# A change to a kernel

A Trainium2 kernel in Tile. Each change is traced through the code before it is run; then its result is given, and at the end why.

## The inputs

From the reference program:

~~~python
D_MODEL = 2048
BATCH = 1
SEQ = 256
DEPTH = 1
DEC_BATCH = 1
DEC_SEQ = 256
PAST_LEN = 128
D_MIX = D_MODEL
W_RG = D_MIX // 2
RG_BLOCKS = 4
RG_BS = W_RG // RG_BLOCKS
RG_C = 8.0
CONV_W = 4
CONV_LEFT = 2
GLA_HEADS = 4
GLA_DV = (D_MIX - W_RG) // GLA_HEADS
GLA_DK = GLA_DV // 2
GK_RANK = 16
GATE_NORM = 16.0
CHUNK = 64
D_FF = 4 * D_MODEL
EPS = 1e-6
QK_W = GLA_HEADS * GLA_DK
V_W = GLA_HEADS * GLA_DV
P_IN = 2 * W_RG + 2 * QK_W + 2 * V_W + 2 * GK_RANK
kernel_name = 'hymba_style_rglru_gla_encoder'
_drawn_inputs = setup_inputs
def setup_inputs(seed: int = 0) -> dict:
    key = jax.random.key(seed)
    ks = jax.random.split(key, 32)
    f32 = jnp.float32
    def nrm(k, shape, scale):
        return scale * jax.random.normal(k, shape, f32)
    def gain(k, n):
        return 1.0 + 0.05 * jax.random.normal(k, (DEPTH, n), f32)
    def lam(k):
        u = jax.random.uniform(k, (DEPTH, W_RG), f32, 0.9, 0.999)
        sg = u ** (1.0 / RG_C)
        return jnp.log(sg) - jnp.log1p(-sg)
    return {
        'x_prompt': jax.random.normal(ks[0], (BATCH, SEQ, D_MODEL), f32),
        'x_sample': jax.random.normal(ks[1], (DEC_BATCH, DEC_SEQ, D_MODEL), f32),
        'norm_mix_pre': gain(ks[2], D_MODEL),
        'w_in': nrm(ks[3], (DEPTH, D_MODEL, P_IN), D_MODEL ** -0.5),
        'rg_conv_w': nrm(ks[4], (DEPTH, CONV_W, W_RG), CONV_W ** -0.5),
        'rg_conv_b': nrm(ks[5], (DEPTH, W_RG), 0.02),
        'rg_a_w_fwd': nrm(ks[6], (DEPTH, RG_BLOCKS, RG_BS, RG_BS), RG_BS ** -0.5),
        'rg_a_b_fwd': nrm(ks[7], (DEPTH, W_RG), 0.02),
        'rg_i_w_fwd': nrm(ks[8], (DEPTH, RG_BLOCKS, RG_BS, RG_BS), RG_BS ** -0.5),
        'rg_i_b_fwd': nrm(ks[9], (DEPTH, W_RG), 0.02),
        'rg_lambda_fwd': lam(ks[10]),
        'rg_a_w_bwd': nrm(ks[11], (DEPTH, RG_BLOCKS, RG_BS, RG_BS), RG_BS ** -0.5),
        'rg_a_b_bwd': nrm(ks[12], (DEPTH, W_RG), 0.02),
        'rg_i_w_bwd': nrm(ks[13], (DEPTH, RG_BLOCKS, RG_BS, RG_BS), RG_BS ** -0.5),
        'rg_i_b_bwd': nrm(ks[14], (DEPTH, W_RG), 0.02),
        'rg_lambda_bwd': lam(ks[15]),
        'gla_gk_w_fwd': nrm(ks[16], (DEPTH, GK_RANK, QK_W), GK_RANK ** -0.5),
        'gla_gk_b_fwd': nrm(ks[17], (DEPTH, QK_W), 0.1),
        'gla_gk_w_bwd': nrm(ks[18], (DEPTH, GK_RANK, QK_W), GK_RANK ** -0.5),
        'gla_gk_b_bwd': nrm(ks[19], (DEPTH, QK_W), 0.1),
        'gla_norm': gain(ks[20], GLA_DV),
        'w_out': nrm(ks[21], (DEPTH, D_MIX, D_MODEL), D_MIX ** -0.5),
        'norm_mix_post': gain(ks[22], D_MODEL),
        'norm_ffn_pre': gain(ks[23], D_MODEL),
        'w_up': nrm(ks[24], (DEPTH, D_MODEL, D_FF), D_MODEL ** -0.5),
        'w_down': nrm(ks[25], (DEPTH, D_FF, D_MODEL), D_FF ** -0.5),
        'norm_ffn_post': gain(ks[26], D_MODEL),
    }
def setup_inputs(seed=0):
    import zlib
    import numpy as np
    out = dict(_drawn_inputs(seed))
    spreads = {}
    factors = {'rg_a_b_fwd': 40.523,
     'rg_i_b_fwd': 23.885,
     'rg_a_b_bwd': 42.371,
     'rg_i_b_bwd': 21.993,
     'gla_gk_b_fwd': 3.536,
     'gla_gk_b_bwd': 3.623}
    for name, (base, spread) in spreads.items():
        noise = np.random.default_rng([zlib.crc32(name.encode()), seed]).standard_normal(out[name].shape)
        drawn = base * np.exp(spread * noise) if base else spread * noise
        out[name] = __import__('jax').numpy.asarray(drawn.astype(out[name].dtype))
    for name, factor in factors.items():
        out[name] = (out[name] * factor).astype(out[name].dtype)
    return out
~~~

## The kernel

This version passes the check below.

~~~python
from collections import deque
from contextlib import ExitStack
import concourse.bass as bass
import concourse.tile as tile
from concourse import mybir
from concourse._compat import with_exitstack
from concourse.masks import make_identity
F32 = mybir.dt.float32
F32R = mybir.dt.float32r
I32 = mybir.dt.int32
AF = mybir.ActivationFunctionType
ALU = mybir.AluOpType
PSUM = bass.MemoryType.PSUM
DRAM = bass.MemoryType.DRAM
P = 128
D = 2048
KD = D // P
TOK = 512
SEQ = 256
NT = TOK // P
H = 4
DK = 128
DV = 256
CH = 64
RANK = 16
FF = 4 * D
NG = 8
GF = FF // P // NG
EPS = 1e-6
VC = 352
C_CONVW = 0
C_CONVB = 32
C_AF, C_IF, C_AB, C_IB = 40, 48, 56, 64
C_LAM = 72
C_GKF, C_GKB = 88, 92
C_GN = 96
NVEC = 98
class Item:
    def __init__(self, src, n, mm, pre=None, post=None):
        self.src, self.n, self.mm, self.pre, self.post = src, n, mm, pre, post
@with_exitstack
def hymba_kernel(ctx: ExitStack, tc: tile.TileContext, x, wz, wv, wg, wo, wu, wd, vec, gkw, nw, out):
    nc = tc.nc
    act, dve, pe, pool = nc.scalar, nc.vector, nc.tensor, nc.gpsimd
    const = ctx.enter_context(tc.tile_pool(name="const", bufs=1))
    ring = ctx.enter_context(tc.tile_pool(name="ring", bufs=3))
    actp = ctx.enter_context(tc.tile_pool(name="actp", bufs=1))
    mrp = ctx.enter_context(tc.tile_pool(name="mrp", bufs=1))
    psp = ctx.enter_context(tc.tile_pool(name="psp", bufs=1, space=PSUM))
    drp = ctx.enter_context(tc.tile_pool(name="drp", bufs=1, space=DRAM))
    ctx.enter_context(tc.manual_schedule())
    def bank(i):
        return psp.tile([P, 512], F32, tag=f"b{i}", name=f"b{i}")
    items = []
    raws, splits = {}, {}
    state = {"dma": 0, "split": 0}
    def issue_dma(upto):
        while state["dma"] <= upto and state["dma"] < len(items):
            i = state["dma"]
            r = ring.tile([P, 1024], F32, tag="raw", name="raw")
            nc.sync.dma_start(out=r[:, :items[i].n], in_=items[i].src)
            raws[i] = r
            state["dma"] += 1
    def issue_split(upto):
        while state["split"] <= upto and state["split"] < len(items):
            i = state["split"]
            n = items[i].n
            r = raws.pop(i)
            hi = ring.tile([P, 1024], F32R, tag="whi", name="whi")
            lo = ring.tile([P, 1024], F32R, tag="wlo", name="wlo")
            act.copy(hi[:, :n], r[:, :n])
            dve.tensor_tensor(out=lo[:, :n], in0=r[:, :n], in1=hi[:, :n].bitcast(F32), op=ALU.subtract)
            splits[i] = (hi, lo)
            state["split"] += 1
    queues = [deque(), deque()]
    def pop():
        for q in queues:
            if q:
                q.popleft()()
    vecs = const.tile([P, NVEC], F32, name="vecs")
    gkw_sb = const.tile([48, 512], F32, name="gkw_sb")
    ident = const.tile([P, P], F32, name="ident")
    ones = const.tile([P, P], F32, name="ones")
    maskf = const.tile([P, P], I32, name="maskf")
    maskb = const.tile([P, P], I32, name="maskb")
    smask = const.tile([P, 520], F32, name="smask")
    nsp = const.tile([P, 32], F32, name="nsp")
    lrT = const.tile([48, TOK], F32, name="lrT")
    stat = const.tile([P, 48], F32, name="stat")
    half = const.tile([P, 1], F32, name="half")
    mr = mrp.tile([P, KD, TOK], F32, tag="mr", name="mr")
    def mr_row(t):
        return mr[:, 4 * t:4 * t + 4, :].rearrange("p a b -> p (a b)")
    for t in range(NT):
        nc.sync.dma_start(out=mr_row(t), in_=x[t * P:(t + 1) * P, :])
    actH = actp.tile([P, KD, TOK], F32R, tag="actH", name="actH")
    actL = actp.tile([P, KD, TOK], F32R, tag="actL", name="actL")
    def rstd_of(dst, src, n):
        pool.tensor_scalar(out=dst, in0=src, scalar1=1.0 / n, scalar2=EPS, op0=ALU.mult, op1=ALU.add)
        pool.tensor_tensor(out=dst, in0=dst, in1=half, op=ALU.pow)
    def split_T(h, t, j, b):
        ps = bank(b)
        for i in range(4):
            k = 4 * j + i
            pe.transpose(out=ps[:, i * P:(i + 1) * P], in_=h[:, k * P:(k + 1) * P], identity=ident)
        v = ps.rearrange("p (a b) -> p a b", b=P)
        hi = actH[:, 4 * j:4 * j + 4, t * P:(t + 1) * P]
        lo = actL[:, 4 * j:4 * j + 4, t * P:(t + 1) * P]
        act.copy(hi, v)
        dve.tensor_tensor(out=lo, in0=v, in1=hi.bitcast(F32), op=ALU.subtract)
    p1 = {}
    vs = {}
    def triple(ps, a, b, first, last):
        (ah, al), (bh, bl) = a, b
        pe.matmul(ps, lhsT=ah, rhs=bh, start=first, stop=False)
        pe.matmul(ps, lhsT=ah, rhs=bl, start=False, stop=False)
        pe.matmul(ps, lhsT=al, rhs=bh, start=False, stop=last)
    def v_mm(c, kp):
        def mm(hi, lo):
            if kp == 0:
                p1["vps"] = [bank(4 * (c % 2) + t) for t in range(NT)]
            for t in range(NT):
                ps = p1["vps"][t]
                for kk in range(2):
                    k = 2 * kp + kk
                    sl = slice(t * P, (t + 1) * P)
                    triple(ps[:, :VC], (actH[:, k, sl], actL[:, k, sl]),
                           (hi[:, kk * VC:(kk + 1) * VC], lo[:, kk * VC:(kk + 1) * VC]),
                           kp == 0 and kk == 0, kp == 7 and kk == 1)
        return mm
    def v_post(c):
        def post():
            v = p1["v"]
            for t in range(NT):
                ps = p1["vps"][t]
                if c == 0:
                    dve.tensor_copy(p1["lr"][:, t, :], ps[:, 0:48])
                    act.copy(v[:, t, 0:16], ps[:, 16:32])
                    act.copy(v[:, t, 16:VC - 32], ps[:, 48:VC])
                else:
                    o = c * VC - 32
                    (act.copy if t % 2 else dve.tensor_copy)(v[:, t, o:o + VC], ps[:, :VC])
            if c == 0:
                queues[0].append(lr_transpose)
                queues[0].append(lr_evac)
        return post
    def lr_transpose():
        p1["lrps"] = bank(4)
        for t in range(NT):
            pe.transpose(out=p1["lrps"][:48, t * P:(t + 1) * P], in_=p1["lr"][:, t, :], identity=ident)
    def lr_evac():
        act.copy(lrT, p1["lrps"][:48, :])
    for c in range(3):
        for kp in range(8):
            items.append(Item(wv[c, kp], 2 * VC, v_mm(c, kp), None, v_post(c) if kp == 7 else None))
    items[0].pre = lambda: open_p1()
    rot = {"n": 0}
    MAINB = [0, 1, 6, 7]
    def main_bank():
        b = bank(MAINB[rot["n"] % 4])
        rot["n"] += 1
        return b
    def zT_items(f, evac):
        st = {}
        def mk(hf):
            def mm(hi, lo):
                if hf == 0:
                    st["ps"] = main_bank()
                for kk in range(8):
                    k = 8 * hf + kk
                    sl = slice(kk * P, (kk + 1) * P)
                    triple(st["ps"], (hi[:, sl], lo[:, sl]), (actH[:, k, :], actL[:, k, :]), k == 0, k == 15)
            return mm
        items.append(Item(wz[f, 0], 1024, mk(0)))
        items.append(Item(wz[f, 1], 1024, mk(1), None, lambda: evac(st["ps"])))
    def wk(tag, dt=F32, shape=(P, TOK)):
        return p1["pool"].tile(list(shape), dt, tag=tag, name=tag)
    gd = {}
    def q_evac(h):
        def f(ps):
            q = wk("q")
            act.activation(q, ps, AF.Copy, scale=DK ** -0.5)
            gd["q", h] = q
        return f
    def k_evac(h):
        def f(ps):
            k = wk("k")
            dve.tensor_copy(k, ps)
            gd["k", h] = k
            steps = gla_steps(h)
            overlap(steps)
        return f
    def overlap(steps):
        pend = list(queues[0])
        keep = max(len(pend) - 2, 0)
        tail = pend[keep:]
        merged = []
        for n, step in enumerate(steps):
            if n < len(tail):
                merged.append(lambda a=tail[n], b=step: (a(), b()))
            else:
                merged.append(step)
        queues[0].clear()
        queues[0].extend(pend[:keep] + merged)
    def rev(t, lo, hi):
        return t[:, lo:hi][:, ::-1]
    def gla_steps(h):
        s = {}
        mA = mr[:, 8 + 2 * h, :]
        mB = mr[:, 9 + 2 * h, :]
        hv = slice(h * DV, (h + 1) * DV)
        v = p1["v"]
        def lg(d, b):
            ps = bank(b)
            pe.matmul(ps, lhsT=gkw_sb[32 * d:32 * d + RANK, h * DK:(h + 1) * DK],
                      rhs=lrT[32 * d:32 * d + RANK, :], start=True, stop=True)
            s["lg", d] = ps
        def decays(d):
            ps = s["lg", d]
            bias = vecs[:, (C_GKF, C_GKB)[d] + h:(C_GKF, C_GKB)[d] + h + 1]
            t1, t2, t3 = wk("t1"), wk("t2"), wk("t3")
            act.activation(t2, ps, AF.Abs, bias=bias)
            act.activation(t2, t2, AF.Exp, scale=-1.0)
            act.activation(t2, t2, AF.Ln, bias=1.0)
            dve.tensor_scalar(out=t1, in0=ps, scalar1=bias, scalar2=0.0, op0=ALU.add, op1=ALU.min)
            dve.tensor_tensor(out=t1, in0=t1, in1=t2, op=ALU.subtract)
            if d == 0:
                dve.tensor_tensor_scan(out=t3, data0=smask[:, 0:TOK], data1=t1, initial=0.0,
                                       op0=ALU.mult, op1=ALU.add)
            else:
                dve.tensor_tensor_scan(out=rev(t3, 0, TOK), data0=rev(smask, 1, TOK + 1), data1=rev(t1, 0, TOK),
                                       initial=0.0, op0=ALU.mult, op1=ALU.add)
            c3 = t3.rearrange("p (c i) -> p c i", i=CH)
            last = c3[:, :, CH - 1:CH] if d == 0 else c3[:, :, 0:1]
            dve.tensor_tensor(out=t2.rearrange("p (c i) -> p c i", i=CH), in0=last.to_broadcast([P, 8, CH]),
                              in1=c3, op=ALU.subtract)
            qe, ke, ks = wk(f"qe{d}"), wk(f"ke{d}"), wk(f"ks{d}")
            dec = p1["dec"].tile([P, 8], F32, tag=f"dec{d}", name=f"dec{d}")
            act.activation(qe, t3, AF.Exp, scale=1.0 / 16)
            act.activation(ke, t3, AF.Exp, scale=-1.0 / 16)
            act.activation(ks, t2, AF.Exp, scale=1.0 / 16)
            act.activation(dec, last.rearrange("p a b -> p (a b)"), AF.Exp, scale=1.0 / 16)
            q, k = gd["q", h], gd["k", h]
            dve.tensor_tensor(out=qe, in0=qe, in1=q, op=ALU.mult)
            dve.tensor_tensor(out=ke, in0=ke, in1=k, op=ALU.mult)
            dve.tensor_tensor(out=ks, in0=ks, in1=k, op=ALU.mult)
            s["qe", d], s["ke", d], s["ks", d], s["dec", d] = qe, ke, ks, dec
        def attn(d, b):
            ps = bank(b)
            for t in range(NT):
                sl = slice(t * P, (t + 1) * P)
                pe.matmul(ps[:, sl], lhsT=s["ke", d][:, sl], rhs=s["qe", d][:, sl], start=True, stop=True)
            s["at", d] = ps
        def select(d):
            dst = (mA, mB)[d]
            pool.memset(dst, 0.0)
            m = (maskf, maskb)[d]
            for t in range(NT):
                sl = slice(t * P, (t + 1) * P)
                dve.copy_predicated(out=dst[:, sl], mask=m, data=s["at", d][:, sl])
            if d == 1:
                dve.tensor_tensor(out=mA, in0=mA, in1=mB, op=ALU.add)
        def ksT(d, b):
            ps = bank(b)
            for t in range(NT):
                sl = slice(t * P, (t + 1) * P)
                pe.transpose(out=ps[:, sl], in_=s["ks", d][:, sl], identity=ident)
            s["ktps", d] = ps
        def ksT_evac(d):
            kt = wk(f"ke{d}")
            act.copy(kt, s["ktps", d])
            s["kt", d] = kt
        def kv(d, c, b):
            ps = bank(b)
            r0 = (c % 2) * CH
            for sq in range(2):
                t = 2 * sq + c // 2
                pe.matmul(ps[:, sq * DV:(sq + 1) * DV], lhsT=s["kt", d][r0:r0 + CH, t * P:(t + 1) * P],
                          rhs=v[r0:r0 + CH, t, hv], start=True, stop=True)
            s["kv", d, c] = ps
        order = {0: [0, 1, 2], 1: [3, 2, 1]}
        home = {(0, 0): "ks0", (0, 1): "t1", (0, 2): "t2", (1, 0): "ks1", (1, 1): "t3", (1, 2): None}
        def state_up(d, n):
            c = order[d][n]
            nxt = c + 1 if d == 0 else c - 1
            tg = home[d, n]
            S = mB if tg is None else wk(tg)
            ps = s["kv", d, c]
            if n == 0:
                dve.tensor_copy(S, ps)
            else:
                prev = s["S", d, c]
                for sq in range(2):
                    sl = slice(sq * DV, (sq + 1) * DV)
                    dve.scalar_tensor_tensor(out=S[:, sl], in0=prev[:, sl],
                                             scalar=s["dec", d][:, 4 * sq + c:4 * sq + c + 1],
                                             in1=ps[:, sl], op0=ALU.mult, op1=ALU.add)
            s["S", d, nxt] = S
        def o_intra(m, b):
            ps = bank(b)
            s["o", m] = ps
            vv = slice(h * DV + m * P, h * DV + (m + 1) * P)
            for t in range(NT):
                sl = slice(t * P, (t + 1) * P)
                pe.matmul(ps[:, sl], lhsT=v[:, t, vv], rhs=mA[:, sl], start=(t == 0), stop=False)
        def o_inter(d, m):
            ps = s["o", m]
            cs = (1, 2, 3) if d == 0 else (0, 1, 2)
            for c in cs:
                for sq in range(2):
                    o = sq * DV + m * P
                    sl = slice(sq * SEQ + c * CH, sq * SEQ + (c + 1) * CH)
                    pe.matmul(ps[:, sl], lhsT=s["S", d, c][:, o:o + P], rhs=s["qe", d][:, sl],
                              start=False, stop=(d == 1 and c == cs[-1] and sq == 1))
        def s0():
            lg(0, 2)
            lg(1, 3)
        def s1():
            decays(0)
        def s2():
            decays(1)
            attn(0, 4)
            ksT(0, 5)
        def s3():
            select(0)
            ksT_evac(0)
            attn(1, 2)
            ksT(1, 3)
        def s4():
            select(1)
            ksT_evac(1)
            kv(0, 0, 4)
            kv(0, 1, 5)
        def s5():
            state_up(0, 0)
            state_up(0, 1)
            kv(0, 2, 2)
            kv(1, 3, 3)
        def s6():
            state_up(0, 2)
            state_up(1, 0)
            kv(1, 2, 4)
            kv(1, 1, 5)
        def s7():
            state_up(1, 1)
            state_up(1, 2)
            for m in range(2):
                o_intra(m, 2 + m)
                o_inter(0, m)
        def s8():
            for m in range(2):
                o_inter(1, m)
        def s9():
            for m in range(2):
                dst = (mA, mB)[m]
                act.copy(dst, s["o", m])
                sq = wk(f"ke{m}")
                act.activation(sq, s["o", m], AF.Square)
                s["sq", m] = sq
        def s10():
            ps = bank(4)
            for m in range(2):
                pe.matmul(ps, lhsT=ones, rhs=s["sq", m], start=(m == 0), stop=(m == 1))
            s["ss"] = ps
        def s11():
            r = wk("rs")
            act.activation(r, s["ss"], AF.Ln, scale=1.0 / DV, bias=stat[:, 47:48])
            act.activation(r, r, AF.Exp, scale=-0.5)
            for m in range(2):
                dst = (mA, mB)[m]
                dve.scalar_tensor_tensor(out=dst, in0=dst, scalar=vecs[:, C_GN + m:C_GN + m + 1], in1=r,
                                         op0=ALU.mult, op1=ALU.mult)
            gd["done", h] = True
        return [s0, s1, s2, s3, s4, s5, s6, s7, s8, s9, s10, s11]
    rg = {}
    def rx_evac(ft):
        n, m = divmod(ft, 2)
        def f(ps):
            xp = p1["xp"]
            act.copy(xp[:, :, 2:2 + SEQ], ps.rearrange("p (s t) -> p s t", s=2))
            xc = wk(f"xc{m}")
            x3 = xc.rearrange("p (s t) -> p s t", s=2)
            dve.tensor_scalar(out=x3, in0=xp[:, :, 0:SEQ], scalar1=vecs[:, C_CONVW + ft:C_CONVW + ft + 1],
                              scalar2=vecs[:, C_CONVB + ft:C_CONVB + ft + 1], op0=ALU.mult, op1=ALU.add)
            for j in range(1, 4):
                c = C_CONVW + 8 * j + ft
                dve.scalar_tensor_tensor(out=x3, in0=xp[:, :, j:j + SEQ], scalar=vecs[:, c:c + 1], in1=x3,
                                         op0=ALU.mult, op1=ALU.add)
            if m == 0:
                rg["xch"] = wk("xch", F32R, (P, 2, TOK))
                rg["xcl"] = wk("xcl", F32R, (P, 2, TOK))
            act.copy(rg["xch"][:, m, :], xc)
            dve.tensor_tensor(out=rg["xcl"][:, m, :], in0=xc, in1=rg["xch"][:, m, :].bitcast(F32), op=ALU.subtract)
            rg["xc", m] = xc
        return f
    def gate_item(ft):
        n, m = divmod(ft, 2)
        s = {}
        cols = (C_AF, C_IF, C_AB, C_IB)
        def mm(hi, lo):
            for g in range(4):
                ps = main_bank()
                for kt in range(2):
                    sl = slice((2 * g + kt) * P, (2 * g + kt + 1) * P)
                    triple(ps, (hi[:, sl], lo[:, sl]), (rg["xch"][:, kt, :], rg["xcl"][:, kt, :]), kt == 0, kt == 1)
                s["ps", g] = ps
        def post():
            for g in range(4):
                o = wk(f"g{g}")
                act.activation(o, s["ps", g], AF.Sigmoid, bias=vecs[:, cols[g] + ft:cols[g] + ft + 1])
                s["g", g] = o
            s["T", 0], s["T", 1] = mr[:, ft, :], wk("T")
            for d in range(2):
                act.activation(s["T", d], s["g", 2 * d], AF.Tanh, scale=nsp[:, 16 + 8 * d + ft:17 + 8 * d + ft])
            queues[1].extend([r1, r2])
        def r1():
            for d in range(2):
                act.activation(s["g", 2 * d], s["g", 2 * d], AF.Exp, scale=nsp[:, 8 * d + ft:8 * d + ft + 1])
            for d in range(2):
                act.activation(s["T", d], s["T", d], AF.Sqrt)
            xc = rg["xc", m]
            for d in range(2):
                dve.tensor_tensor(out=s["g", 2 * d + 1], in0=s["g", 2 * d + 1], in1=xc, op=ALU.mult)
        def r2():
            for d in range(2):
                a, i, T = s["g", 2 * d], s["g", 2 * d + 1], s["T", d]
                dve.scalar_tensor_tensor(out=T, in0=a, scalar=1.0, in1=T, op0=ALU.add, op1=ALU.mult)
                dve.tensor_tensor(out=i, in0=i, in1=T, op=ALU.mult)
                for sq in range(2):
                    lo, hi = sq * SEQ, (sq + 1) * SEQ
                    w = (lambda t: t[:, lo:hi]) if d == 0 else (lambda t: rev(t, lo, hi))
                    dve.tensor_tensor_scan(out=w(T), data0=w(a), data1=w(i), initial=0.0, op0=ALU.mult, op1=ALU.add)
            dve.tensor_tensor(out=mr[:, ft, :], in0=s["T", 0], in1=s["T", 1], op=ALU.add)
            rg["done", ft] = True
        items.append(Item(wg[ft], 1024, mm, None, post))
    def g_evac(j):
        def f(ps):
            assert gd.get(("done", j // 2))
            t = wk("q")
            act.activation(t, ps, AF.Sigmoid)
            dve.tensor_tensor(out=t, in0=t, in1=ps, op=ALU.mult)
            dve.tensor_tensor(out=mr[:, 8 + j, :], in0=mr[:, 8 + j, :], in1=t, op=ALU.mult)
        return f
    def gate_evac(j):
        def f(ps):
            assert rg.get(("done", j))
            t, u = wk("k"), wk("q")
            act.activation(t, ps, AF.Square)
            dve.tensor_scalar(out=t, in0=t, scalar1=0.044715, scalar2=1.0, op0=ALU.mult, op1=ALU.add)
            dve.tensor_tensor(out=t, in0=t, in1=ps, op=ALU.mult)
            act.activation(u, t, AF.Tanh, scale=0.7978845608028654)
            dve.scalar_tensor_tensor(out=u, in0=u, scalar=1.0, in1=ps, op0=ALU.add, op1=ALU.mult)
            dve.scalar_tensor_tensor(out=mr[:, j, :], in0=mr[:, j, :], scalar=0.5, in1=u, op0=ALU.mult, op1=ALU.mult)
        return f
    for n in range(4):
        zT_items(n, q_evac(n))
        if n:
            gate_item(2 * n - 2)
        zT_items(4 + n, k_evac(n))
        if n:
            gate_item(2 * n - 1)
        zT_items(8 + 2 * n, rx_evac(2 * n))
        zT_items(9 + 2 * n, rx_evac(2 * n + 1))
    for j in range(8):
        zT_items(24 + j, g_evac(j))
        if j < 2:
            gate_item(6 + j)
    for j in range(8):
        zT_items(16 + j, gate_evac(j))
    def open_p1():
        st = ExitStack()
        p1["stack"] = st
        p1["pool"] = st.enter_context(tc.tile_pool(name="p1", bufs=1))
        p1["dec"] = st.enter_context(tc.tile_pool(name="decp", bufs=1))
        p1["v"] = wk("v", F32, (P, NT, H * DV))
        p1["lr"] = wk("lr", F32, (P, NT, 48))
        p1["xp"] = wk("xp", F32, (P, 2, SEQ + 3))
        pool.memset(p1["xp"][:, :, 0:2], 0.0)
        pool.memset(p1["xp"][:, :, SEQ + 2:SEQ + 3], 0.0)
    p2 = {}
    KPO = [4, 5, 6, 7, 0, 1, 2, 3]
    def mix_split(kp, s):
        sl = slice(s * 256, (s + 1) * 256)
        ks = slice(2 * kp, 2 * kp + 2)
        act.copy(actH[:, ks, sl], mr[:, ks, sl])
        dve.tensor_tensor(out=actL[:, ks, sl], in0=mr[:, ks, sl], in1=actH[:, ks, sl].bitcast(F32), op=ALU.subtract)
    def open_p2():
        while queues[0] or queues[1]:
            pop()
        p1["stack"].close()
        p2["f"] = ctx.enter_context(tc.tile_pool(name="fp", bufs=1))
        p2["pool"] = ctx.enter_context(tc.tile_pool(name="p2", bufs=2))
        p2["wpost"] = p2["f"].tile([P, D], F32, tag="wpost", name="wpost")
        nc.sync.dma_start(out=p2["wpost"], in_=nw[1:2, :].to_broadcast([P, D]))
    def g2_mm(s, c, j, kp):
        def mm(hi, lo):
            if j == 0:
                b0 = 2 * (c % 2)
                p2["ps"] = [bank(b0), bank(b0 + 1)]
            for i in range(2):
                t = 2 * s + i
                sl = slice(t * P, (t + 1) * P)
                for kk in range(2):
                    k = 2 * kp + kk
                    triple(p2["ps"][i], (actH[:, k, sl], actL[:, k, sl]),
                           (hi[:, kk * 512:(kk + 1) * 512], lo[:, kk * 512:(kk + 1) * 512]),
                           j == 0 and kk == 0, j == 7 and kk == 1)
        return mm
    def g2_pre(s, c, j):
        def pre():
            if s == 0 and c == 0:
                if j == 0:
                    open_p2()
                    mix_split(KPO[0], 0)
                if j < 7:
                    mix_split(KPO[j + 1], 0)
            if s == 0 and c == 1:
                mix_split(KPO[j], 1)
            if c == 0 and j == 0:
                p2["mw"] = [p2["pool"].tile([P, D], F32, tag=f"mw{i}", name=f"mw{i}", bufs=1) for i in range(2)]
            if s == 0 and c == 2 and j == 0:
                nc.sync.dma_start(out=mr_row(0), in_=x[0:P, :])
                nc.sync.dma_start(out=mr_row(1), in_=x[P:2 * P, :])
                nc.sync.dma_start(out=mr_row(3), in_=nw[2:3, :].to_broadcast([P, D]))
        return pre
    def g2_post(s, c):
        def post():
            for i in range(2):
                t = 2 * s + i
                ps = p2["ps"][i]
                sl = slice(c * 512, (c + 1) * 512)
                dve.tensor_tensor(out=p2["mw"][i][:, sl], in0=ps, in1=p2["wpost"][:, sl], op=ALU.mult)
                jk = p2["pool"].tile([P, 512], F32, tag="jk", name="jk")
                act.activation(jk, ps, AF.Square, accum_out=stat[:, 4 + 4 * t + c:5 + 4 * t + c])
                if c == 3:
                    queues[0].extend(tail_steps(t, p2["mw"][i]))
        return post
    x1d = drp.tile([TOK, D], F32, name="x1d")
    def tail_steps(t, mw):
        slot = mr_row(t % 2)
        rs = stat[:, 20 + t:21 + t]
        rs2 = stat[:, 24 + t:25 + t]
        def a():
            dve.tensor_reduce(out=rs, in_=stat[:, 4 + 4 * t:8 + 4 * t], axis=mybir.AxisListType.X, op=ALU.add)
            rstd_of(rs, rs, D)
            dve.scalar_tensor_tensor(out=mw, in0=mw, scalar=rs, in1=slot, op0=ALU.mult, op1=ALU.add)
            act.activation(slot, mw, AF.Square, accum_out=rs2)
            rstd_of(rs2, rs2, D)
        def b():
            nc.scalar.dma_start(out=x1d[t * P:(t + 1) * P, :], in_=mw)
            dve.scalar_tensor_tensor(out=slot, in0=mw, scalar=rs2, in1=mr_row(3), op0=ALU.mult, op1=ALU.mult)
        def c():
            split_T(slot, t, 0, 4)
            split_T(slot, t, 1, 5)
        def d():
            split_T(slot, t, 2, 6)
            split_T(slot, t, 3, 7)
            if t < 2:
                nc.scalar.dma_start(out=slot, in_=x[(t + 2) * P:(t + 3) * P, :])
        return [a, b, c, d]
    for s in range(2):
        for c in range(4):
            for j, kp in enumerate(KPO):
                items.append(Item(wo[c, kp], 1024, g2_mm(s, c, j, kp), g2_pre(s, c, j),
                                  g2_post(s, c) if j == 7 else None))
    def up_items(g, fi, banks, sl):
        st = {}
        w = sl.stop - sl.start
        ft = g * GF + fi
        def mk(hf):
            def mm(hi, lo):
                if g == 0 and fi == 0 and hf == 0 and sl.start == 0:
                    p2["fH"] = p2["f"].tile([P, GF, TOK], F32R, tag="fH", name="fH")
                    p2["fL"] = p2["f"].tile([P, GF, TOK], F32R, tag="fL", name="fL")
                if hf == 0:
                    st["ps"] = bank(banks[fi % len(banks)])
                for kk in range(8):
                    k = 8 * hf + kk
                    ws = slice(kk * P, (kk + 1) * P)
                    triple(st["ps"][:, :w], (hi[:, ws], lo[:, ws]), (actH[:, k, sl], actL[:, k, sl]), k == 0, k == 15)
            return mm
        def post():
            ps = st["ps"][:, :w]
            r = p2["pool"].tile([P, 512], F32, tag="jk", name="jk")
            f = p2["pool"].tile([P, 512], F32, tag="ft", name="ft")
            act.activation(r[:, :w], ps, AF.Relu)
            dve.scalar_tensor_tensor(out=f[:, :w], in0=ps, scalar=0.0, in1=r[:, :w], op0=ALU.max, op1=ALU.mult)
            act.copy(p2["fH"][:, fi, sl], f[:, :w])
            dve.tensor_tensor(out=p2["fL"][:, fi, sl], in0=f[:, :w], in1=p2["fH"][:, fi, sl].bitcast(F32),
                              op=ALU.subtract)
        items.append(Item(wu[ft, 0], 1024, mk(0)))
        items.append(Item(wu[ft, 1], 1024, mk(1), None, post))
    def down_items(g):
        last = g == NG - 1
        for c in range(4):
            st = {}
            for kp in range(4):
                def mm(hi, lo, c=c, kp=kp, st=st):
                    if kp == 0:
                        b0 = 4 if c % 2 == 0 else 0
                        st["ps"] = [bank(b0 + t) for t in range(NT)]
                    for t in range(NT):
                        sl = slice(t * P, (t + 1) * P)
                        for kk in range(2):
                            k = 2 * kp + kk
                            triple(st["ps"][t], (p2["fH"][:, k, sl], p2["fL"][:, k, sl]),
                                   (hi[:, kk * 512:(kk + 1) * 512], lo[:, kk * 512:(kk + 1) * 512]),
                                   k == 0, k == GF - 1)
                def post(c=c, st=st):
                    cs = slice(c * 512, (c + 1) * 512)
                    for t in range(NT):
                        y = p2["y"][:, t, cs]
                        if g == 0:
                            if t % 2:
                                act.copy(y, st["ps"][t])
                            else:
                                dve.tensor_copy(y, st["ps"][t])
                            continue
                        dve.tensor_tensor(out=y, in0=st["ps"][t], in1=y, op=ALU.add)
                        if last:
                            jk = p2["pool"].tile([P, 512], F32, tag="jk", name="jk")
                            act.activation(jk, y, AF.Square, accum_out=stat[:, 4 + 4 * t + c:5 + 4 * t + c])
                            dve.tensor_tensor(out=y, in0=y, in1=p2["wpost2"][:, cs], op=ALU.mult)
                    if last and c == 3:
                        for t in range(NT):
                            final(t)
                def pre(c=c, kp=kp):
                    if g == 0 and c == 0 and kp == 0:
                        while queues[0]:
                            pop()
                        p2["y"] = mrp.tile([P, NT, D], F32, tag="mr", name="y")
                        p2["wpost2"] = p2["f"].tile([P, D], F32, tag="wpost", name="wpost2")
                        nc.sync.dma_start(out=p2["wpost2"], in_=nw[3:4, :].to_broadcast([P, D]))
                    if last and c == 0 and kp == 0:
                        p2["x1"] = actp.tile([P, NT, D], F32, tag="actH", name="x1")
                        for t in range(NT):
                            nc.scalar.dma_start(out=p2["x1"][:, t, :], in_=x1d[t * P:(t + 1) * P, :])
                items.append(Item(wd[g, c, kp], 1024, mm, pre, post if kp == 3 else None))
    def final(t):
        rs = stat[:, 20 + t:21 + t]
        dve.tensor_reduce(out=rs, in_=stat[:, 4 + 4 * t:8 + 4 * t], axis=mybir.AxisListType.X, op=ALU.add)
        rstd_of(rs, rs, D)
        dve.scalar_tensor_tensor(out=p2["x1"][:, t, :], in0=p2["y"][:, t, :], scalar=rs, in1=p2["x1"][:, t, :],
                                 op0=ALU.mult, op1=ALU.add)
        (nc.sync, nc.scalar)[t % 2].dma_start(out=out[t * P:(t + 1) * P, :], in_=p2["x1"][:, t, :])
    for fi in range(GF):
        up_items(0, fi, [0, 1, 2, 3], slice(0, 256))
    for fi in range(GF):
        up_items(0, fi, [4, 5, 6, 7], slice(256, 512))
    for g in range(NG):
        if g:
            for fi in range(GF):
                up_items(g, fi, [4, 5, 6, 7], slice(0, TOK))
        down_items(g)
    make_identity(nc, ident)
    pool.memset(half, -0.5)
    p0s = ExitStack()
    p0 = p0s.enter_context(tc.tile_pool(name="p0", bufs=2))
    wpre = p0.tile([P, D], F32, name="wpre", bufs=1)
    nc.scalar.dma_start(out=wpre, in_=nw[0:1, :].to_broadcast([P, D]))
    nc.scalar.dma_start(out=vecs, in_=vec)
    nc.scalar.dma_start(out=gkw_sb, in_=gkw)
    issue_dma(2)
    for t in range(NT):
        hh = p0.tile([P, D], F32, tag="h", name="h")
        act.activation(hh, mr_row(t), AF.Square, accum_out=stat[:, t:t + 1])
        rstd_of(stat[:, t:t + 1], stat[:, t:t + 1], D)
        dve.scalar_tensor_tensor(out=hh, in0=mr_row(t), scalar=stat[:, t:t + 1], in1=wpre, op0=ALU.mult, op1=ALU.mult)
        for j in range(4):
            split_T(hh, t, j, (4 * t + j) % 8)
    pool.memset(ones, 1.0)
    pool.memset(stat[:, 47:48], EPS)
    pool.memset(smask, 1.0)
    pool.memset(smask[:, 0:512].rearrange("p (c i) -> p c i", i=CH)[:, :, 0:1], 0.0)
    pool.memset(smask[:, 512:513], 0.0)
    mt = p0.tile([P, 2, P], F32, name="mt", bufs=1)
    pool.affine_select(out=mt[:, 0, :], in_=ones, pattern=[[1, P]], compare_op=ALU.is_ge, fill=0.0, base=0,
                       channel_multiplier=-1)
    pool.affine_select(out=mt[:, 1, :], in_=ones, pattern=[[-1, P]], compare_op=ALU.is_ge, fill=0.0, base=0,
                       channel_multiplier=1)
    pool.memset(mt[0:CH, 0, CH:P], 0.0)
    pool.memset(mt[CH:P, 1, 0:CH], 0.0)
    dve.tensor_copy(maskf, mt[:, 0, :])
    dve.tensor_copy(maskb, mt[:, 1, :])
    lam = vecs[:, C_LAM:C_LAM + 16]
    e = p0.tile([P, 6, 16], F32, name="sp", bufs=1)
    act.activation(e[:, 0], lam, AF.Abs)
    act.activation(e[:, 0], e[:, 0], AF.Exp, scale=-1.0)
    dve.tensor_scalar(out=e[:, 1], in0=e[:, 0], scalar1=2.0, scalar2=None, op0=ALU.add)
    dve.reciprocal(out=e[:, 1], in_=e[:, 1])
    dve.tensor_tensor(out=e[:, 1], in0=e[:, 0], in1=e[:, 1], op=ALU.mult)
    dve.tensor_tensor(out=e[:, 2], in0=e[:, 1], in1=e[:, 1], op=ALU.mult)
    dve.memset(e[:, 3], 2.0 / 17)
    for k in range(15, 0, -2):
        dve.tensor_tensor(out=e[:, 3], in0=e[:, 3], in1=e[:, 2], op=ALU.mult)
        dve.tensor_scalar(out=e[:, 3], in0=e[:, 3], scalar1=2.0 / k, scalar2=None, op0=ALU.add)
    dve.tensor_tensor(out=e[:, 3], in0=e[:, 3], in1=e[:, 1], op=ALU.mult)
    dve.tensor_scalar(out=e[:, 4], in0=lam, scalar1=-1.0, scalar2=0.0, op0=ALU.mult, op1=ALU.max)
    dve.tensor_tensor(out=e[:, 3], in0=e[:, 3], in1=e[:, 4], op=ALU.add)
    dve.tensor_scalar(out=nsp[:, 0:16], in0=e[:, 3], scalar1=-8.0, scalar2=None, op0=ALU.mult)
    dve.tensor_scalar(out=nsp[:, 16:32], in0=e[:, 3], scalar1=4.0, scalar2=None, op0=ALU.mult)
    p0s.close()
    issue_split(1)
    for i, it in enumerate(items):
        if it.pre:
            it.pre()
        issue_split(i + 2)
        issue_dma(i + 5)
        it.mm(*splits.pop(i))
        if it.post:
            it.post()
        pop()
_INS = ["x", "wz", "wv", "wg", "wo", "wu", "wd", "vec", "gkw", "nw"]
def _pack(inputs):
    import numpy as np
    g = {k: np.asarray(v) for k, v in inputs.items()}
    c = np.ascontiguousarray
    a = {}
    a["x"] = c(np.concatenate([g["x_prompt"].reshape(-1, D), g["x_sample"].reshape(-1, D)], 0))
    w = g["w_in"][0]
    rx, rgt, q, k, v, gg, lrf, lrb = np.split(w, [1024, 2048, 2560, 3072, 4096, 5120, 5136], axis=1)
    z = np.concatenate([q, k, rx, rgt, gg], 1)
    def stat_tiles(m):
        n = m.shape[1] // P
        return c(m.reshape(2, 8, P, n, P).transpose(3, 0, 2, 1, 4).reshape(n, 2, P, 1024))
    a["wz"] = stat_tiles(z)
    vv = np.concatenate([lrf, v[:, :16], lrb, v[:, 16:]], 1)
    a["wv"] = c(vv.reshape(8, 2, P, 3, VC).transpose(3, 0, 2, 1, 4).reshape(3, 8, P, 2 * VC))
    gates = np.stack([g[n][0] for n in ("rg_a_w_fwd", "rg_i_w_fwd", "rg_a_w_bwd", "rg_i_w_bwd")], 0)
    a["wg"] = c(gates.reshape(4, 4, 2, P, 2, P).transpose(1, 4, 3, 0, 2, 5).reshape(8, P, 1024))
    def mov_tiles(m):
        n = m.shape[0] // 256
        return c(m.reshape(n, 2, P, 4, 512).transpose(3, 0, 2, 1, 4).reshape(4, n, P, 1024))
    a["wo"] = mov_tiles(g["w_out"][0])
    a["wu"] = stat_tiles(g["w_up"][0])
    a["wd"] = c(g["w_down"][0].reshape(NG, 4, 2, P, 4, 512).transpose(0, 4, 1, 3, 2, 5).reshape(NG, 4, 4, P, 1024))
    cols = [g["rg_conv_w"][0].reshape(4, 8, P).transpose(2, 0, 1).reshape(P, 32)]
    for n in ("rg_conv_b", "rg_a_b_fwd", "rg_i_b_fwd", "rg_a_b_bwd", "rg_i_b_bwd", "rg_lambda_fwd", "rg_lambda_bwd",
              "gla_gk_b_fwd", "gla_gk_b_bwd", "gla_norm"):
        cols.append(g[n][0].reshape(-1, P).T)
    a["vec"] = c(np.concatenate(cols, 1))
    gk = np.zeros((48, 512), g["gla_gk_w_fwd"].dtype)
    gk[0:16] = g["gla_gk_w_fwd"][0]
    gk[32:48] = g["gla_gk_w_bwd"][0]
    a["gkw"] = gk
    a["nw"] = c(np.stack([g[n][0] for n in ("norm_mix_pre", "norm_mix_post", "norm_ffn_pre", "norm_ffn_post")], 0))
    return a
def kernel(**inputs):
    import concourse.bacc as _bacc
    import concourse.tile as _tile
    from concourse import mybir as _mybir
    from concourse.bass_utils import run_bass_kernel_spmd as _run
    packed = _pack(inputs)
    nc = _bacc.Bacc("TRN2", target_bir_lowering=False, num_devices=1)
    arrays, args = {}, []
    for name in _INS:
        arr = packed[name]
        arrays[f"in_{name}_dram"] = arr
        args.append(nc.dram_tensor(f"in_{name}_dram", arr.shape, _mybir.dt.from_np(arr.dtype), kind="ExternalInput").ap())
    args.append(nc.dram_tensor("out_0_dram", (TOK, D), F32, kind="ExternalOutput").ap())
    with _tile.TileContext(nc) as tc:
        hymba_kernel(tc, *args)
    r = _run(nc, [arrays], core_ids=[0])
    o = r.results[0]["out_0_dram"]
    return o[:SEQ].reshape(1, SEQ, D), o[SEQ:].reshape(1, SEQ, D)
~~~

## The check

Each version is built for the chip and then run in the instruction-level simulator with its race detector on. The run must end, and the outputs must be finite and agree with the reference within bounds. A version can fail by a data race, a semaphore race, a deadlock, NaN or inf, wrong values, a read of memory that it has not written, or a refusal by the build. The simulator fills memory that was never written with NaN and refuses most reads of bytes that still belong to an earlier tile. Tile gives a tile its slot at its first write; tiles of one tag take their slots in the order in which the code first writes them, while other ready work may be reordered; a deadlock over slots is found when the kernel is built.

## Change 1, to the kernel above

~~~diff
--- before.py
+++ after.py
@@ -700,13 +700,14 @@
     dve.tensor_scalar(out=nsp[:, 0:16], in0=e[:, 3], scalar1=-8.0, scalar2=None, op0=ALU.mult)
     dve.tensor_scalar(out=nsp[:, 16:32], in0=e[:, 3], scalar1=4.0, scalar2=None, op0=ALU.mult)
     p0s.close()
-    issue_split(1)
+    issue_split(2)
+    issue_dma(5)
     for i, it in enumerate(items):
         if it.pre:
             it.pre()
-        issue_split(i + 2)
-        issue_dma(i + 5)
         it.mm(*splits.pop(i))
+        issue_split(i + 3)
+        issue_dma(i + 6)
         if it.post:
             it.post()
         pop()
~~~

### Trace

1. The hunks.
   - Before the loop, `issue_split(1)` becomes `issue_split(2)`, and `issue_dma(5)` is added. Both touch the `ring` tags `raw`, `whi`, `wlo` (bufs=3), `raws`, `splits` and `state`.
   - In the loop, `issue_split(i + 2)` and `issue_dma(i + 5)` ahead of the matmuls are removed.
   - After `it.mm(...)` and before `it.post()`, `issue_split(i + 3)` and `issue_dma(i + 6)` are added. No bank, shape or operand changes.

2. Prologue by hand. The earlier `issue_dma(2)` puts items 0, 1, 2 in raw slots 0, 1, 2. `issue_split(2)` pops `raws[0..2]`, all present, and fills three `whi` and three `wlo` slots, each written for the first time. `issue_dma(5)` loads items 3, 4, 5 into raw slots 0, 1, 2. Their last readers are `act.copy(hi[:, :n], r[:, :n])` and the `dve.tensor_tensor` of splits 0 to 2, already in the code. Old trip 0 did split 2 and these loads, only after `open_p1()`; splits 0 and 1 already stood before the loop.

3. Does doing it before `open_p1` touch memory of `p1`? `ring` was entered at the top and stays open; `p1` and `decp` are entered in `open_p1`, after `p0s.close()` in both versions. The tags lie in separate pools, so the suspicion closes at `ring = ctx.enter_context(...)`.

4. Trip 0. `mm(0)` takes `splits.pop(0)`, written in the prologue. Next `issue_split(3)` pops `raws[3]` and takes `whi`/`wlo` slot 0, whose last readers are the triples of `mm(0)`, now written above it. `issue_dma(6)` takes raw slot 0, last read by split 3, just above. Trip 1: `mm(1)` uses split 1, split 4 takes slot 1, load 7 takes raw slot 1. Had the split stayed ahead of `mm(i)` with `i + 3`, a fourth live tile would have needed a slot whose reader came later; the new position avoids that.

5. A middle trip. The list has 24 `wv` items, 64 + 8 of z and gates, 64 of `wo`, 32 + 112 up and 128 down: 432. At i=95, `mm(95)`, split 98, load 101, then `gate_evac(7)`, `pop()`, then trip 96's `pre` runs `open_p2`. Split 98 needs only `raws[98]`, loaded at trip 92, and slot 98 % 3 = 2, last read by `mm(95)`. `mm(96)` needs split 96, issued at trip 93.

6. The last trips. At i=428 split 431 is issued; from 429 on `state["split"] < len(items)` stops the loop, and loads end at i=425. `mm(431)` pops split 431. No key is missing.

7. Can ScalarE and TensorE wait on each other? Split i+3 now stands on ScalarE and VectorE ahead of `post(i)`, so the evacuation waits for `mm(i)`. It would wait for that matmul anyway, as it reads its banks, or for earlier ones. `mm(i)` waits for split i, issued three trips earlier, and for banks evacuated by posts and steps written before it. For instance `s7`'s `o_intra` and the next `main_bank()` follow all their evacuations in code order. No edge points to a later instruction, so there is no cycle.

8. The sync queue. `issue_dma(i + 6)` now precedes the `pre` loads of trip i+1, such as `wpost`, `mr_row(0)` and `wpost2`. That load waits for split i+3, which waits for `mm(i)`; none of these needs the later `pre` load. On the ScalarE queue, `x1` at trip 416 writes tag `actH` after the last up-projection matmuls, all at trips before 416. The edge stays backward.

9. Completion order. The Trainium skill's DMA page says that queue order is not completion order and that the full semaphore count is the ordering. Each split reads `r`, the tile the load wrote, so Tile tracks that dependence and generates the wait; the same covers a reload of a slot after its readers.

10. Values and first writes. Splits read only `raw` and the `whi` tile that they have just written; posts, pops and pres never touch `raw`, `whi` or `wlo`, so swapping them alters no operand. Within each tag the first-write order is unchanged: `raw`, `whi`, `wlo` still go by item number, while tags `q`, `k`, `jk`, `mr`, `actH` are untouched. Space is unchanged, with bufs still 3. PSUM groups keep their start flags and bank rotation.

11. Weighing. Nothing found leads to a fault. The riskiest access is split i+3 overwriting the slot of item i; it closes at `it.mm(*splits.pop(i))` standing directly above it. The change only moves the splits and loads ahead of post, pop and the next pre, so a pass is expected.

Verdict before the run: it passes the check (chance of passing: 95 in 100).

### Result

The version deadlocked.

~~~text
DeadlockException: Deadlock detected!
Tile b4_575 (needed by I-579, InstMatmult from kernel.py::115) is waiting for a slot of tag 'b4' (without tag= or offset=, a tile's tag is its name) of pool 'psp' (bufs=1); all of that tag's slots are held by b4_570.
Tile raw_607 (needed by I-608, InstDMACopy from kernel.py::61) is waiting for a slot of tag 'raw' (without tag= or offset=, a tile's tag is its name) of pool 'ring' (bufs=3); all of that tag's slots are held by raw_496, raw_526, raw_556.
Tile whi_603 (needed by I-605, InstTensorCopy from kernel.py::71) is waiting for a slot of tag 'whi' (without tag= or offset=, a tile's tag is its name) of pool 'ring' (bufs=3); all of that tag's slots are held by whi_492, whi_522, whi_552.
If the tiles on a line above must be live at the same time, raise bufs= for their tag or give some of them another tag.
  line 762, in kernel: with _tile.TileContext(nc) as tc:
~~~

## Trying a fix

The message says that the matmul I-579 needs a `b4` tile while `b4_570` holds the only slot, and that `whi_603` and `raw_607` wait too. The post of item 7 queues `lr_transpose` and `lr_evac`; trip 7 pops only the first, which takes `bank(4)`. At trip 8, `mm(8)` asks for banks 4 to 7 ahead of the pop of `lr_evac`. Before the change ScalarE reached that copy freely. The added `issue_split(i + 3)` now puts split 11 in front of it, and split 11 needs the `whi` slot of item 8, read by `mm(8)`. Load 14 waits for split 11. A repair can keep the deferred `lr_evac` from holding a bank that `mm(8)` needs. Bank 0 is emptied by item 7's post and next taken at item 16, so both queued steps can stay.

~~~diff
--- before.py
+++ after.py
@@ -146,5 +146,5 @@
         return post
     def lr_transpose():
-        p1["lrps"] = bank(4)
+        p1["lrps"] = bank(0)
         for t in range(NT):
             pe.transpose(out=p1["lrps"][:48, t * P:(t + 1) * P], in_=p1["lr"][:, t, :], identity=ident)
~~~

With `bank(0)`, `mm(8)` waits only for banks 4 to 7, last evacuated in the prologue, so split 11 and then `lr_evac` can proceed. Bank 0 is evacuated in trip 7's post before the transposes, and `lr_evac` at trip 8 precedes its use at item 16. No space is added. The later banks of `gla_steps`, the gates, `split_T` and the down projection are all read before their next claim in code order, so a second hidden cycle seems unlikely. Chance of passing: 94 in 100.

The patched version passed the check.

The run confirms that moving the `lr_transpose` tile to bank 0 cures the deadlock, with change 1 intact; the patched version was not run on a chip. The transposes now also wait for item 7's evacuation of bank 0, and item 16 waits for `lr_evac`; both waits point backward in the code. The forecast's "waits only for banks 4 to 7" leaves out split 8, issued at trip 5. The code shows no other place to mend.

## Why change 1 failed

A matmul that takes a PSUM slot waits for the last reader of the slot's previous tile. This kernel enters `tc.manual_schedule()`, so ScalarE's instructions keep the order of the code, and nothing ahead of that reader may wait for the same matmul. Before the change, trip 8 put only split 10 ahead of `lr_evac`, and split 10 needed the `whi` slot of item 7, whose matmuls came earlier.

On a chip. The build stops while the instructions are being ordered, so no program exists and nothing reaches a chip.

The trace in hindsight. Step 7 went wrong. It says `mm(i)` waits for banks "evacuated by posts and steps written before it" and that "No edge points to a later instruction". Its examples were `o_intra` and `main_bank()`, never `p1["lrps"] = bank(4)`, whose reader `act.copy(lrT, p1["lrps"][:48, :])` is written after `mm(8)`. The passing kernel already had that forward edge. Step 7 also says that the evacuation would wait for `mm(i)` anyway or for earlier matmuls; `lr_evac` reads only the transposes' bank, so its wait for `mm(8)` through split 11 is new.

Step 4 justified split i+3 by its reader standing above it, which makes the split wait for `mm(i)`; it did not ask whether `mm(i)` itself waits for something behind that split. Its hand run stopped at trip 1 and step 5 resumed at 95, so the c=0 to c=1 border was never walked. Running trips 7 and 8 with bank numbers would have shown the cycle. Step 11 inherits the error. The counts in step 5 hold.

To carry over. When a buffer refill that waits for a matmul is moved ahead of queued evacuation steps on the same in-order engine, list each bank that this matmul takes and check that its previous reader is not one of those later steps. Walk the trips where a queue is filled or banks change hands, not only the first, a middle and the last.
